# A change to a kernel

A Trainium2 kernel in raw Bass for eight cores. Each change is traced through the code before it is run; then its result is given, and at the end why.

## The inputs

From the reference program:

~~~python
D_MODEL = 1024
BATCH = 8
SEQ = 2048
DEPTH = 4
N_META = 16
EXPAND = 2
D_INNER = EXPAND * D_MODEL
POOL_WINDOWS = (2, 4, 8, 16)
N_POOL_GROUPS = len(POOL_WINDOWS)
POOL_GROUP = D_INNER // N_POOL_GROUPS
GLA_HEADS = 4
GLA_DK_TOTAL = D_INNER // 2
GLA_DK = GLA_DK_TOTAL // GLA_HEADS
GLA_DV = D_INNER // GLA_HEADS
GATE_RANK = 16
GATE_TAU = 16.0
CHUNK = 64
EPS = 1e-6
N_POOL_LAYERS = (DEPTH + 1) // 2
N_GLA_LAYERS = DEPTH // 2
GLA_IN = 2 * GLA_DK_TOTAL + 2 * D_INNER + GATE_RANK
kernel_name = "hybrid_pool_gla_meta_trunk"
def setup_inputs(seed: int = 0) -> dict:
    key = jax.random.key(seed)
    ks = jax.random.split(key, 16)
    f32 = jnp.float32
    nrm = lambda k, shape, s: jax.random.normal(k, shape, f32) * s
    return {
        "x": nrm(ks[0], (BATCH, SEQ, D_MODEL), 1.0),
        "meta": nrm(ks[1], (N_META, D_MODEL), 1.0),
        "final_norm": 1.0 + nrm(ks[2], (D_MODEL,), 0.02),
        "pool_norm": 1.0 + nrm(ks[3], (N_POOL_LAYERS, D_MODEL), 0.02),
        "pool_w_in": nrm(ks[4], (N_POOL_LAYERS, D_MODEL, 2 * D_INNER), D_MODEL ** -0.5),
        "pool_w_grp": nrm(ks[5], (N_POOL_LAYERS, N_POOL_GROUPS, POOL_GROUP, POOL_GROUP), POOL_GROUP ** -0.5),
        "pool_scale": 1.0 + nrm(ks[6], (N_POOL_LAYERS, D_INNER), 0.02),
        "pool_w_out": nrm(ks[7], (N_POOL_LAYERS, D_INNER, D_MODEL), D_INNER ** -0.5),
        "gla_norm": 1.0 + nrm(ks[8], (N_GLA_LAYERS, D_MODEL), 0.02),
        "gla_w_in": nrm(ks[9], (N_GLA_LAYERS, D_MODEL, GLA_IN), D_MODEL ** -0.5),
        "gla_w_gate2": nrm(ks[10], (N_GLA_LAYERS, GATE_RANK, GLA_DK_TOTAL), GATE_RANK ** -0.5),
        "gla_b_gate": nrm(ks[11], (N_GLA_LAYERS, GLA_DK_TOTAL), 0.1),
        "gla_head_norm": 1.0 + nrm(ks[12], (N_GLA_LAYERS, D_INNER), 0.02),
        "gla_w_out": nrm(ks[13], (N_GLA_LAYERS, D_INNER, D_MODEL), D_INNER ** -0.5),
    }
~~~

## The kernel

This version passes the check below. Parts that the changes do not touch are left out, as marked.

~~~python
from contextlib import ExitStack
import heapq
import numpy as np
import concourse.bass as bass
import concourse.mybir as mybir
from concourse.bass_utils import run_bass_kernel_spmd
F32 = mybir.dt.float32
BF16 = mybir.dt.bfloat16
AF = mybir.ActivationFunctionType
ALU = mybir.AluOpType
D = 1024
SEQ = 2048
NMETA = 16
L = SEQ + NMETA
# ... lines 15 to 19 left out
class Buf:
    __slots__ = ("name", "lw", "rd", "psum", "lo", "hi", "phase", "over")
    def __init__(self, name, psum=False, lo=None, hi=None, phase=None):
        self.name = name
        self.lw = None
        self.rd = []
        self.psum = psum
        self.lo, self.hi, self.phase = lo, hi, phase
        self.over = []
class Op:
    __slots__ = ("i", "eng", "fn", "deps", "dur", "tail", "sem", "bytes", "idx", "semval", "done", "prio", "users", "nd", "vc", "start", "lat", "port", "boost")
class Prog:
# ... lines 32 to 40 left out
        deps = {}
# ... lines 42 to 68 left out
        op.deps = deps
# ... lines 70 to 72 left out
        op.eng, op.fn, op.dur, op.tail = eng, fn, dur, tail
# ... lines 74 to 78 left out
    def op(self, eng, fn, reads, writes, dur, tail=150.0, port=False):
        o = self._new(eng, fn, reads, writes, dur, tail)
        o.port = port
        return o
    def dma(self, queue, sem, fn, reads, writes, nbytes, lat=0.0):
        op = self._new(queue, fn, reads, writes, 570.0 if queue == "pool" else 60.0, 0.0)
        op.lat = lat
        op.sem, op.bytes = sem, nbytes
        self.dsems.setdefault(sem, 0)
        return op
    def schedule(self):
# ... lines 90 to 103 left out
        def release(o):
            t = 0.0
            for d in o.deps:
                do = ops[d]
                lat = self.SEM + (self.PE_SLACK if o.eng == "pe" else 0.0)
                if do.eng == o.eng and do.sem is None:
# ... lines 110 to 117 left out
        while left:
# ... lines 119 to 149 left out
            if o.sem is None:
# ... lines 151 to 179 left out
    def place(self):
# ... lines 181 to 183 left out
        for e in ENGS:
            for o in self.order[e]:
                if o.sem is None:
                    cnt[e] += 1
                    o.idx = cnt[e]
        for o in self.seq:
            if o.sem is not None:
# ... lines 191 to 195 left out
        for o in self.seq:
            k = known[o.eng]
            waits = {}
            for d, raw in sorted(o.deps.items(), reverse=True):
                do = ops[d]
                if do.sem is None:
# ... lines 202 to 216 left out
            for key, val in waits.items():
                for d in o.deps:
                    do = ops[d]
                    dk = do.eng if do.sem is None else do.sem
# ... lines 221 to 226 left out
            if o.sem is None:
# ... lines 228 to 231 left out
            self.q[o.eng].append((waits, o))
    def emit(self, nc, E):
# ... lines 234 to 236 left out
        def replay(e, h):
            for waits, o in self.q[e]:
# ... lines 239 to 243 left out
                if o.sem is not None:
# ... lines 245 to 248 left out
        def _(h):
            replay("pe", h)
        @block.scalar
        def _(h):
            replay("act", h)
        @block.vector
        def _(h):
            replay("dve", h)
        @block.gpsimd
        def _(h):
            replay("pool", h)
        @block.sync
# ... lines 261 to 269 stand in the diff
            inv[g, t] = float(w) / min(t + 1, w)
    c[:, 256:320] = inv.reshape(1, 64)
    return c
BLOCKS = [([0, 1], 0, 144)] + [([2 * k, 2 * k + 1], 144 + 256 * (k - 1), 256) for k in range(1, 8)] + [([16], 1936, 128)]
NB = len(BLOCKS)
# ... lines 275 to 282 stand in the diff
    return 0 if i == 0 else NMETA + (i - 1) * 128
def free_n(ap):
# ... lines 285 to 288 left out
def build(n_layers=4):
    nc = bass.Bass("TRN2", target_bir_lowering=False, dynamic_dma_scratch_size=4096)
# ... lines 291 to 336 stand in the diff
        ("ke0", 6144, BF16, [128, 2, 256]), ("ke1", 7168, BF16, [128, 2, 256]),
        ("kd0", 8192, BF16, [128, 2, 2, 128]), ("kd1", 9216, BF16, [128, 2, 2, 128]),
# ... lines 339 to 343 left out
        ("sg0", 22144, F32, [128, 2, 256]), ("gs0", 22144, F32, [128, 2, 256]),
        ("sg1", 24192, F32, [128, 2, 256]), ("gs1", 24192, F32, [128, 2, 256]),
# ... lines 346 to 362 stand in the diff
    for name, lo, dtype, shape in plan:
        size = (2 if dtype == BF16 else 4) * int(np.prod(shape[1:]))
        T[name] = nc.alloc_sbuf_tensor_at(name, shape, dtype, offset=base + lo)
        b = Buf(name, lo=lo, hi=lo + size)
# ... lines 367 to 370 left out
        A[name] = b
    yTT = [nc.alloc_sbuf_tensor_at("yTT%d" % i, [128, 2, 4, 128], BF16, offset=base + 26240 + 2048 * i) for i in range(3)]
    def mm(reads, writes, lst, side=1):
        dur = 0.0
        for o_, l_, r_, st, sp_ in lst:
            dur += max(28.0, (free_n(r_) / 2.4 + 2.5) / side)
        def fn(e):
            ins = None
            for o_, l_, r_, st, sp_ in lst:
                ins = e.matmul(o_, lhsT=l_, rhs=r_, start=st, stop=sp_)
            return ins
        P.op("pe", fn, reads, writes, dur, 170.0)
    def act(reads, writes, out_, in_, func, scale=1.0, bias=0.0, psum=False):
        dur = free_n(in_) / 1.2 + (165.0 if psum else 200.0)
        for v in (scale, bias):
            if not isinstance(v, float):
                dur += 93.0
        kw = {}
        if not (isinstance(bias, float) and bias == 0.0):
            kw["bias"] = bias
        return P.op("act", lambda e: e.activation(out=out_, in_=in_, func=func, scale=scale, **kw), reads, writes, dur, 60.0)
    def dve_dur(n):
        return n / 0.96 + 150.0
    def stt(reads, writes, out_, a, s, b, op0, op1):
        P.op("dve", lambda e: e.scalar_tensor_tensor(out=out_, in0=a, scalar=s, in1=b, op0=op0, op1=op1),
             reads, writes, dve_dur(free_n(out_)) + (0.0 if isinstance(s, float) else 55.0), 40.0, not any(b_.psum for b_ in reads))
    def tt(eng, reads, writes, out_, a, b, op):
        n = free_n(out_)
        P.op(eng, lambda e: e.tensor_tensor(out=out_, in0=a, in1=b, op=op), reads, writes,
             dve_dur(n) if eng == "dve" else n * 1.95 + 180.0, 60.0, not any(b_.psum for b_ in reads))
    def copy(eng, reads, writes, out_, a):
        n = free_n(out_)
        P.op(eng, lambda e: e.tensor_copy(out=out_, in_=a), reads, writes,
             dve_dur(n) if eng == "dve" else n * 1.0 + 190.0, 60.0, eng == "pool")
    def dma(queue, sem, out_, in_, reads, writes, nbytes):
        P.dma(queue, sem, lambda q: q.dma_start(out=out_, in_=in_), reads, writes, nbytes)
    b_tri, b_iw, b_seg, b_kem, b_mtri = Buf("tri"), Buf("iw"), Buf("seg"), Buf("kem"), Buf("mtri")
    b_ones, b_eps, b_nb = Buf("ones"), Buf("eps"), Buf("nb")
# ... lines 409 to 411 left out
    P.op("pool", lambda e: e.memset(seg[:], 1.0), [], [b_seg], 600.0)
    P.op("pool", lambda e: e.memset(seg[:, :].rearrange("p (s m) -> p s m", s=4)[:, :, 0:1], 0.0), [], [b_seg], 200.0)
    def warm(k):
        mm([b_ones], [bank[0]], [(PS[0][:, 0:128], ones[:], ones[:], True, True) for _ in range(k)])
    pscale = lambda j, c: vec[:, 16 * j + c:16 * j + c + 1]
# ... lines 417 to 423 stand in the diff
        if after is not None:
            op.deps[after.i] = True
# ... lines 426 to 437 left out
        for _ in range(min(k, len(pend))):
            pend.pop(0)[1]()
    def load_unit(ui):
        if ui >= len(units):
            return
        li, u = units[ui]
        s = ui % 2
        W = Wt[s]
        if li % 2 == 0:
            if ui == 0:
# ... lines 448 to 453 stand in the diff
                          "Wi%d%d" % (p, q), Wb[s][p][2 * q:2 * q + 2])
                piece(3, 0)
# ... lines 456 to 476 left out
    def defer(k, fn):
        later.append([k, fn])
# ... lines 479 to 490 left out
    def proj_bank():
        b = projs[0][rot[0] % len(projs[0])]
        rot[0] += 1
        return b
    orot = [0]
    outs = [(4, 5, 6)]
    def out_bank():
        b = outs[0][orot[0] % len(outs[0])]
        orot[0] += 1
        return b
    statb = [7]
    def fold(ui, part):
        s = ui % 2
        W = Wt[s]
# ... lines 505 to 507 left out
        for mt in (2 * part, 2 * part + 1):
# ... lines 509 to 519 left out
    def fold_later(ui):
# ... lines 521 to 586 stand in the diff
        mm([hnTb[t_] for t_ in tiles] + [b_wglr], [bank[b]],
# ... lines 588 to 619 stand in the diff
            po = PS[b][:, 0:2 * w].rearrange("p (f m) -> p f m", f=2)
# ... lines 621 to 628 stand in the diff
        outs[0] = (4, 5, 6)
        statb[0] = 7
        for gi in range(4):
            ui = ui0 + gi
# ... lines 633 to 635 left out
            W = Wt[s]
            Wc = W[0][:, :].rearrange("p (kc n) -> p kc n", kc=8)
            Wz = W[1][:, :].rearrange("p (k kc n) -> p k kc n", k=2, kc=8)
            Wo = W[2][:, :].rearrange("p (oc n) -> p oc n", oc=4)
            def pool_block(bi, gi=gi, ui=ui, s=s, Wo=Wo, w=w, u=u, Wc=Wc, Wz=Wz):
                tiles, c0, n = BLOCKS[bi]
# ... lines 642 to 659 left out
                def uproj(ks=(0, 1)):
# ... lines 661 to 667 left out
                    for k in ks:
                        b = proj_bank()
                        pu = PS[b][:, 0:2 * n].rearrange("p (f m) -> p f m", f=2)
                        mm(rd + Wb[s][0], [bank[b]],
                           [(pu[:, f, :], Wc[:, kc, (2 * k + f) * 128:(2 * k + f + 1) * 128], hnT[:, kc, c0:c0 + n], kc == 0, kc == 7)
                            for f in range(2) for kc in range(8)])
                        for f in range(2):
                            act([bank[b], b_vec], [A[Un]], U[:, 2 * k + f, 16:16 + n], pu[:, f, :], AF.Copy,
# ... lines 676 to 682 stand in the diff
                            load_unit(ui + 2)
                    e_ = 16 + n
                    steps = {2: [], 4: [("SA", "U", 14, 1), ("SB", "SA", 16, 2)],
# ... lines 686 to 692 left out
                    if w == 2:
                        fin = "SA" if bi % 2 else "SB"
                        tt("pool", [A[Un]], [A[fin]], T[fin][:, :, 16:e_], U[:, :, 15:e_ - 1], U[:, :, 16:e_], ALU.subtract)
                        if bi == 0:
                            P.op("pool", lambda e, fin=fin: e.memset(T[fin][:, :, 16:17], 0.0), [], [A[fin]], 200.0)
                        F = T[fin]
                        stt([A[fin], A[Yn]], [A[Yn]], Y[:, :, 0:n], F[:, :, 16:e_], 0.5, Y[:, :, 0:n], ALU.mult, ALU.mult)
                        defer(LAG[w], finish)
# ... lines 701 to 718 stand in the diff
            parts = [pool_block(bi) for bi in range(NB)]
            for bi, (zproj, uproj, chain) in enumerate(parts):
                if li == 0 and gi == 0:
# ... lines 722 to 751 stand in the diff
                pump(3 if bi > 1 or ui > 0 else 0)
# ... lines 753 to 758 stand in the diff
    def gla_layer(li, ui0):
        j = li // 2
        last = li == n_layers - 1
        steps = [(hd, bi) for hd in range(4) for bi in range(NB)]
        NS = len(steps)
# ... lines 764 to 766 left out
        def offs_of(bi):
# ... lines 768 to 774 stand in the diff
            return s, [W[0][:, 0:2048].rearrange("p (kc n) -> p kc n", kc=8), W[0][:, 2048:4096].rearrange("p (kc n) -> p kc n", kc=8),
                       W[1][:, :].rearrange("p (kc n) -> p kc n", kc=8), W[2][:, :].rearrange("p (kc n) -> p kc n", kc=8),
                       W[3][:, :].rearrange("p (oc n) -> p oc n", oc=4)]
        def gates(k_):
            if k_ >= NS:
                return
            hd, bi = steps[k_]
            tiles, c0, n = BLOCKS[bi]
# ... lines 783 to 839 left out
        def v(k_):
# ... lines 841 to 844 left out
            for t_, o, m in offs_of(bi):
# ... lines 846 to 854 left out
                act([bank[b]], [A[vn]], T[vn][:, :], PS[b][:, :], AF.Copy, psum=True)
        def z(k_):
            hd, bi = steps[k_]
            s, (Wq, Wk, Wv, Wz, Wo) = weights(hd)
# ... lines 859 to 865 stand in the diff
                    gn = "gs%d" % (2 * ((bi + 1) % 2) + k)
                    gs, gsb = T[gn][:, :, :].rearrange("p a b -> p (a b)"), A[gn]
                    act([bank[b]], [gsb], gs, PS[b][:, :], AF.Exp, scale=-1.0, psum=True)
                    act([gsb], [gsb], gs, gs, AF.Ln, bias=1.0)
# ... lines 870 to 872 left out
            sz, b_sz = T["sz%d" % (k_ % 3)], A["sz%d" % (k_ % 3)]
# ... lines 874 to 884 left out
        def att(k_):
            hd, bi = steps[k_]
            tiles, c0, n = BLOCKS[bi]
            par = k_ % 2
            qe, ke, am, b_am = T["qe%d" % par], T["ke%d" % par], T["am%d" % par], A["am%d" % par]
            todo = [x for x in offs_of(bi) if not (last and x[0] == 0)]
            lhs = lambda t_, o, dc: kem[:, dc, :, :].rearrange("p a b -> p (a b)") if t_ == 0 else ke[:, dc, o:o + 128]
# ... lines 892 to 898 stand in the diff
                    tt("dve", [bank[3], b_mk], [b_am], am[:, o:o + m], PS[3][:, o:o + m], mk[:, 0:m], ALU.mult)
        def core(k_, k):
            hd, bi = steps[k_]
            t_, o, m = offs_of(bi)[k]
            par = k_ % 2
            qe, am = T["qe%d" % par], T["am%d" % par]
            b_qe, b_am = A["qe%d" % par], A["am%d" % par]
            sz, b_sz = T["sz%d" % (k_ % 3)], A["sz%d" % (k_ % 3)]
            vn = "vb%d" % (t_ % 3)
            vb = T[vn]
            yt, o2, o2s, os = T["yt"], T["o2"], T["o2s"], T["os"]
            if tok(bi):
# ... lines 911 to 914 left out
                st, b_st = T["st%d" % k], A["st%d" % k]
                P.op("act", lambda e: e.activation(out=T["sq0"][:], in_=PS[5][:, :], func=AF.Square, accum_out=st[:, 0:1]),
                     [bank[5]], [A["sq0"], b_st], 620.0, 60.0)
                act([b_st, b_eps], [b_st], st[:, 0:1], st[:, 0:1], AF.Ln, scale=1.0 / 512, bias=epsc[:, 0:1])
                act([b_st], [b_st], st[:, 0:1], st[:, 0:1], AF.Exp, scale=-0.5)
                gn = "gs%d" % (2 * ((bi + 1) % 2) + k)
# ... lines 921 to 926 stand in the diff
                po = PS[5][:, 0:4 * m].rearrange("p (f m) -> p f m", f=4)
                lst = []
                sn = ["Sb%d%d" % ((t_ + 1) % 2, dc) for dc in range(2)]
                for ec in range(4):
                    lst.append((po[:, ec, :], vb[:, ec * 128:(ec + 1) * 128], am[:, o:o + m], True, t_ == 0))
                    if t_ > 0:
                        for dc in range(2):
                            lst.append((po[:, ec, :], T[sn[dc]][:, ec * 128:(ec + 1) * 128], qe[:, dc, o:o + m], False, dc == 1))
# ... lines 935 to 947 stand in the diff
            if t_ == NT - 1:
# ... lines 949 to 966 left out
        def scale(k_):
            hd, bi = steps[k_]
            if tok(bi):
                return
            tiles, c0, n = BLOCKS[bi]
# ... lines 972 to 985 stand in the diff
        slot()
# ... lines 987 to 992 left out
        for k_, (hd, bi) in enumerate(steps):
# ... lines 994 to 996 left out
            if bi == 0:
                s = ui % 2
                for q in range(4):
                    wo = Wt[s][3][:, 1024 * q:1024 * q + 1024]
                    P.op("dve", lambda e, wo=wo, q=q, hd=hd: e.tensor_scalar(out=wo, in0=wo, scalar1=hnorm(j, hd * 4 + q), scalar2=None, op0=ALU.mult),
# ... lines 1002 to 1009 stand in the diff
            slot()
# ... lines 1011 to 1019 left out
            defer(1, lambda k_=k_: scale(k_))
            def finish(k_=k_, hd=hd, bi=bi, ui=ui):
                s, (Wq, Wk, Wv, Wz, Wo) = weights(hd)
# ... lines 1023 to 1039 stand in the diff
                fold_later(ui + 1)
            if bi == NB - 1:
                assert not pend
# ... lines 1043 to 1055 stand in the diff
    for _ in range(40):
        slot()
    P.schedule()
    P.refine()
# ... lines 1060 to 1062 left out
    for o in P.ops:
        if o.sem is not None and o.sem.startswith("out"):
# ... lines 1065 to 1073 left out
def prep_inputs(x, meta, final_norm, pool_norm, pool_w_in, pool_w_grp, pool_scale, pool_w_out,
# ... lines 1075 to 1080 left out
    for li in range(4):
        j = li // 2
        for gi in range(4):
            W = wp[4 * li + gi]
# ... lines 1085 to 1103 left out
    wglrp = np.zeros((2, 128, 8, 32), np.float32)
    wg2p = np.zeros((2, 128, 1024), np.float32)
    for j in range(2):
        vecp[:, 16 * j:16 * j + 16] = pool_scale[j].reshape(16, 128).T
        vecp[:, 32 + 16 * j:48 + 16 * j] = gla_head_norm[j].reshape(16, 128).T
        vecp[:, 64 + 8 * j:72 + 8 * j] = gla_b_gate[j].reshape(8, 128).T
        wglrp[j, :, :, 0:16] = gla_w_in[j][:, 6144:6160].reshape(8, 128, 16).transpose(1, 0, 2)
        for q in range(4):
# ... lines 1112 to 1131 stand in the diff
                             gla_norm, gla_w_in, gla_w_gate2, gla_b_gate, gla_head_norm, gla_w_out)
    if _n_layers not in _NC_CACHE:
# ... lines 1134 to 1138 left out
~~~

## The check

Each version is built for the chip and then run in the instruction-level simulator with its race detector on. The run must end, and the outputs must be finite and agree with the reference within bounds. A version can fail by a data race, a semaphore race, a deadlock, NaN or inf, wrong values, a read of memory that it has not written, or a refusal by the build. The simulator fills memory that was never written with NaN and refuses most reads of bytes that still belong to an earlier tile. The race detector takes semaphore waits and drains, with what follows from them, as order. Queue order serves between TensorE's matmuls and transposes, except in the row-tile case below; on another engine it does not order a compute instruction's write after an earlier compute instruction's read, whatever the distance. It also counts as data races, when nothing orders them, two engines on one PSUM bank and 32-partition quadrant, reads included; two matmuls from different row tiles of one tiling mode into one bank and quadrant; and two Pool instructions in which different Q7 cores both read or both write the same 16 partitions, the cores being counted from each operand's start partition. A wait on an engine's compute instruction covers its earlier compute instructions. Most reads of SBUF or PSUM bytes last written under another tensor's name are refused, padding included.

## Change 1, to the kernel above

~~~diff
--- before.py
+++ after.py
@@ -261,9 +261,10 @@
         def _(h):
             replay("sp", h)
 def host_consts():
-    c = np.zeros((128, 512), np.float32)
+    c = np.zeros((128, 384), np.float32)
     c[:, 320:336] = np.tile(np.concatenate([np.triu(np.ones((16, 16), np.float32)), np.zeros((16, 16), np.float32)]), (4, 1))
-    c[:, 0:128] = c[:, 128:256] = np.triu(np.ones((128, 128), np.float32))
+    c[:, 0:128] = np.triu(np.ones((128, 128), np.float32))
+    c[:, 128:256] = np.eye(128, dtype=np.float32)
     inv = np.ones((4, 16), np.float32)
     for g, w in enumerate(WINS):
         for t in range(16):
@@ -275,8 +276,7 @@
 BOOST = 8000.0
 LAZY = 4
 LZ = (1,)
-FT = NB - 2
-FB = NB - 2
+PEN = (1, 2, 3)
 GROUPS = (1, 3, 2, 0)
 LAG = {2: 2, 4: 2, 8: 4, 16: 4}
 def tile_col0(i):
@@ -291,46 +291,46 @@
     dt = lambda name, shape: nc.dram_tensor(name, shape, F32, kind="ExternalInput").ap()
     x = dt("x", [128, 8 * L])
     gainT = dt("gainT", [128, 40])
+    gainR = dt("gainR", [5, 1024])
     wpack = dt("wpack", [16, 128, 16384])
     vecp = dt("vecp", [128, 80])
     wglrp = dt("wglrp", [2, 128, 8 * 32])
     wg2p = dt("wg2p", [2, 128, 1024])
-    cst = dt("cst", [128, 512])
+    cst = dt("cst", [128, 384])
     out = nc.dram_tensor("out", [128, 8 * SEQ], F32, kind="ExternalOutput").ap()
     P = Prog()
     es = ExitStack()
     E = es.enter_context
     sb = lambda name, shape, dtype: E(nc.sbuf_tensor(name, shape, dtype))
     hS = sb("h", [128, 8 * L], F32)
-    hB = [hS[:, 8 * c0:8 * (c0 + n)].rearrange("p (k n) -> p k n", k=8) for _, c0, n in BLOCKS]
+    h0 = hS[:, 0:8 * BLOCKS[0][2]].rearrange("p (k n) -> p k n", k=8)
+    hT = [None] + [hS[:, 8 * c0:8 * (c0 + n)].rearrange("p (k n) -> p k n", n=D) for _, c0, n in BLOCKS[1:]]
     hnT = sb("hnT", [128, 8, L], BF16)
     Wt = [[sb("W%d%d" % (s, p), [128, 4096], BF16) for p in range(4)] for s in range(2)]
-    tri = sb("tri", [128, 256], BF16)
+    tri = sb("tri", [128, 128], BF16)
     seg = sb("seg", [128, 512], BF16)
     kem = sb("kem", [128, 2, 4, 32], BF16)
     mtri = sb("mtri", [128, 16], BF16)
     ones = sb("ones", [128, 128], BF16)
-    invw = sb("invw", [128, 64], F32)
+    invw = sb("invw", [128, 48], F32)
     vec = sb("vec", [128, 80], F32)
     nbias = sb("nbias", [128, 16], F32)
     gT = sb("gT", [128, 40], F32)
     epsc = sb("epsc", [128, 1], F32)
+    nst = sb("nst", [128, 2], F32)
     Wglr = sb("Wglr", [128, 8, 32], BF16)
     wg2 = sb("wg2", [128, 512], BF16)
     glrT = sb("glrT", [128, L], BF16)
-    sqA = sb("sqA", [128, 4, 256], F32)
-    sqh_ = [sb("sqh%d" % i, [128, 256], BF16) for i in range(2)]
-    sql_ = [sb("sql%d" % i, [128, 256], BF16) for i in range(2)]
+    gB = sb("gB", [128, D], F32)
     PS = [E(nc.psum_tensor("ps%d" % i, [128, 512], F32)) for i in range(8)]
     bank = [Buf("bank%d" % i, psum=True) for i in range(8)]
-    hb = [Buf("h%d" % i) for i in range(NB)]
+    hb = [[Buf("h%d%d" % (i, k)) for k in range(max(1, BLOCKS[i][2] // 128))] for i in range(NB)]
     hnTb = [Buf("hnT%d" % i) for i in range(NT)]
     Wb = [[[Buf("W%d%d%d" % (s, p, q)) for q in range(4)] for p in range(4)] for s in range(2)]
     b_vec, b_gT = Buf("vec"), Buf("gT")
     b_glrT = [Buf("glrT%d" % i) for i in range(NB)]
     b_wglr, b_wg2 = Buf("wglr"), [Buf("wg2a"), Buf("wg2b")]
-    b_sqA = Buf("sqA")
-    b_sqh_, b_sql_ = [Buf("sqh0"), Buf("sqh1")], [Buf("sql0"), Buf("sql1")]
+    b_gB, b_nst = Buf("gB"), [Buf("nst0"), Buf("nst1")]
     plan = [
         ("Eq", 0, F32, [128, 2, 256]), ("Ek", 2048, F32, [128, 2, 256]),
         ("qe0", 4096, BF16, [128, 2, 256]), ("qe1", 5120, BF16, [128, 2, 256]),
@@ -346,17 +346,19 @@
         ("Y0", 26240, BF16, [128, 4, 256]), ("sz0", 26240, BF16, [128, 4, 256]),
         ("Y1", 28288, BF16, [128, 4, 256]), ("sz1", 28288, BF16, [128, 4, 256]),
         ("Y2", 30336, BF16, [128, 4, 256]), ("sz2", 30336, BF16, [128, 4, 256]),
-        ("U1", 32384, F32, [128, 4, 272]), ("onesf", 0, F32, [128, 128]), ("sqT", 22144, F32, [128, 8, 128]), ("yt", 32384, F32, [128, 4, 256]),
+        ("U1", 32384, F32, [128, 4, 272]), ("onesf", 0, F32, [128, 128]), ("grow", 512, F32, [128, 1024]), ("idn", 4608, BF16, [128, 128]), ("hn2", 5120, BF16, [128, 1024]), ("hn3", 7168, BF16, [128, 1024]), ("yt", 32384, F32, [128, 4, 256]),
         ("SA", 36736, F32, [128, 4, 272]), ("o2", 36736, BF16, [128, 4, 128]), ("o2s", 37760, F32, [128, 2, 128]),
-        ("rs", 38784, F32, [128, 256]), ("os", 39808, BF16, [128, 256]), ("am0", 40320, BF16, [128, 256]),
-        ("am1", 41088, BF16, [128, 256]),
+        ("rs", 38784, F32, [128, 144]), ("os", 39360, BF16, [128, 144]), ("am0", 39648, BF16, [128, 256]),
+        ("am1", 40160, BF16, [128, 256]),
         ("gs2", 32384, F32, [128, 2, 256]), ("gs3", 34432, F32, [128, 2, 256]),
         ("sq0", 36736, BF16, [128, 512]), ("y0", 37760, BF16, [128, 512]), ("y1", 38784, BF16, [128, 512]),
-        ("st0", 40832, F32, [128, 1]), ("st1", 40864, F32, [128, 1]),
+        ("st0", 40672, F32, [128, 1]), ("st1", 40704, F32, [128, 1]),
         ("yT00", 26240, BF16, [128, 4, 128]), ("yT01", 27264, BF16, [128, 4, 128]), ("yT10", 28288, BF16, [128, 4, 128]),
-        ("yT11", 29312, BF16, [128, 4, 128]), ("yT20", 30336, BF16, [128, 4, 128]), ("yT21", 31360, BF16, [128, 4, 128]), ("Sb10", 41600, BF16, [128, 512]), ("Sb11", 42624, BF16, [128, 512]),
+        ("yT11", 29312, BF16, [128, 4, 128]), ("yT20", 30336, BF16, [128, 4, 128]), ("yT21", 31360, BF16, [128, 4, 128]), ("Sb10", 41664, BF16, [128, 512]), ("Sb11", 42688, BF16, [128, 512]),
+        ("hn0", 43712, BF16, [128, 1024]), ("hn1", 45760, BF16, [128, 1024]),
+        ("sqA", 43712, F32, [128, 4, 144]), ("sqh", 41088, BF16, [128, 144]), ("sql", 41376, BF16, [128, 144]),
     ]
-    ARENA = 43648
+    ARENA = 47808
     arena = sb("arena", [128, ARENA // 4], F32)
     base = nc.sbuf_base - ARENA
     A, T = {}, {}
@@ -417,7 +419,7 @@
     hnorm = lambda j, c: vec[:, 32 + 16 * j + c:32 + 16 * j + c + 1]
     def load_x(bi):
         tiles, c0, n = BLOCKS[bi]
-        dma("pool", "x%d" % bi, hS[:, 8 * c0:8 * (c0 + n)], x[:, 8 * c0:8 * (c0 + n)], [], [hb[bi]], 128 * 8 * n * 4)
+        dma("pool", "x%d" % bi, hS[:, 8 * c0:8 * (c0 + n)], x[:, 8 * c0:8 * (c0 + n)], [], hb[bi], 128 * 8 * n * 4)
     units = [(li, u) for li in range(n_layers) for u in range(4)]
     def wload(ui, p, c0, c1, dst, name, bufs, after=None):
         op = P.dma("pool", name, lambda q: q.dma_start(out=dst, in_=wpack[ui][:, c0:c1]), [], bufs, 128 * (c1 - c0) * 4)
@@ -448,6 +450,7 @@
                 wg_at[ui] = (Wt[1][2][:, 2048:4096], Wb[1][2][2:4])
                 load_x(0)
                 load_x(1)
+                dma("pool", "cst5", T["idn"][:], cst[:, 128:256], [], [A["idn"]], 65536)
                 wload(ui, 2, 0, 2048, wg_at[ui][0], "Wg", Wb[1][2][2:4])
                 def piece(p, q):
                     wload(ui, p, 4096 * p + 2048 * q, 4096 * p + 2048 * q + 2048, W[p][:, 2048 * q:2048 * q + 2048],
@@ -521,66 +524,72 @@
         if ui < len(units) and units[ui][0] % 2 == 0:
             for part in range(4):
                 defer(part + 1, lambda part=part: fold(ui, part))
-    def norm1(bi, eng="pool", after=None, direct=False):
-        tiles, c0, n = BLOCKS[bi]
-        hts = [hnTb[t_] for t_ in tiles]
+    def norm1(eng="pool"):
+        n = BLOCKS[0][2]
+        hts = [hnTb[0], hnTb[1]]
         m = n // 2
-        sqh, sql, b_sqh, b_sql = sqh_[bi % 2], sql_[bi % 2], b_sqh_[bi % 2], b_sql_[bi % 2]
-        hf = hnT[:, :, c0:c0 + n].bitcast(F32).rearrange("p (k a) m -> p k a m", a=2)
-        qa = sqA[:, :, 0:n].rearrange("p k (a m) -> p k a m", a=2)
-        if direct and bi == NB - 1:
-            act([hb[bi]], [A["sqT"]], T["sqT"][:], hB[bi][:, :, :], AF.Square)
-            return
-        op = act([hb[bi]], [b_sqA], sqA[:, :, 0:n], hB[bi][:, 0:4, :], AF.Square)
-        if after is not None:
-            op.deps[after.i] = True
-        act([hb[bi]], hts, hf, hB[bi][:, 4:8, :].rearrange("p k (a m) -> p k a m", a=2), AF.Square)
-        if direct:
-            return
-        tt(eng, [b_sqA] + hts, hts, hf, qa, hf, ALU.add)
+        sqA, sqh, sql = T["sqA"], T["sqh"], T["sql"]
+        hf = hnT[:, :, 0:n].bitcast(F32).rearrange("p (k a) m -> p k a m", a=2)
+        qa = sqA[:, :, :].rearrange("p k (a m) -> p k a m", a=2)
+        act(hb[0], [A["sqA"]], sqA[:, :, :], h0[:, 0:4, :], AF.Square)
+        act(hb[0], hts, hf, h0[:, 4:8, :].rearrange("p k (a m) -> p k a m", a=2), AF.Square)
+        tt(eng, [A["sqA"]] + hts, hts, hf, qa, hf, ALU.add)
         tt(eng, hts, hts, hf[:, 0:2], hf[:, 0:2], hf[:, 2:4], ALU.add)
         tt(eng, hts, hts, hf[:, 0], hf[:, 0], hf[:, 1], ALU.add)
-        sh, sl = [t_[:, 0:n].rearrange("p (a m) -> p a m", a=2) for t_ in (sqh, sql)]
-        act(hts, [b_sqh], sh, hf[:, 0], AF.Copy)
-        tt(eng, hts + [b_sqh], [b_sql], sl, hf[:, 0], sh, ALU.subtract)
-    halves = {bi: [Buf("fin0"), Buf("fin1")] for bi in (NB - 2, NB - 1)}
-    def norm2(li, bi):
-        tiles, c0, n = BLOCKS[bi]
-        hts = [hnTb[t_] for t_ in tiles]
-        k_ = bi % 2
-        sqh, sql, b_sqh, b_sql = sqh_[k_], sql_[k_], b_sqh_[k_], b_sql_[k_]
+        sh, sl = [t_[:, :].rearrange("p (a m) -> p a m", a=2) for t_ in (sqh, sql)]
+        act(hts, [A["sqh"]], sh, hf[:, 0], AF.Copy)
+        tt(eng, hts + [A["sqh"]], [A["sql"]], sl, hf[:, 0], sh, ALU.subtract)
+    def norm2(nl):
+        n = BLOCKS[0][2]
+        hts = [hnTb[0], hnTb[1]]
+        sqh, sql = T["sqh"], T["sql"]
         sbk = proj_bank() if statb[0] is None else statb[0]
-        if li == n_layers and bi >= FB:
-            hf = hnT[:, :, c0:c0 + n].bitcast(F32).rearrange("p (k a) m -> p k a m", a=2)
-            onesf = T["onesf"]
-            if bi == NB - 1:
-                mm([A["sqT"], A["onesf"]], [bank[sbk]], [(PS[sbk][:, 0:n], onesf[:], T["sqT"][:, k, :], k == 0, k == 7) for k in range(8)], 0.25)
-            else:
-                mm([b_sqA, A["onesf"]] + hts, [bank[sbk]], [(PS[sbk][:, 0:n], onesf[:], sqA[:, k, 0:n], k == 0, False) for k in range(4)]
-                   + [(PS[sbk][:, 0:n].rearrange("p (a m) -> p a m", a=2), onesf[:], hf[:, k], False, k == 3) for k in range(4)], 0.25)
-        else:
-            mm([b_sqh, b_sql, b_ones], [bank[sbk]], [(PS[sbk][:, 0:n], ones[:], sqh[:, 0:n], True, False),
-                                                     (PS[sbk][:, 0:n], ones[:], sql[:, 0:n], False, True)])
+        mm([A["sqh"], A["sql"], b_ones], [bank[sbk]], [(PS[sbk][:, 0:n], ones[:], sqh[:, 0:n], True, False),
+                                                       (PS[sbk][:, 0:n], ones[:], sql[:, 0:n], False, True)])
         r = PS[sbk][:, 0:n]
         b_rb = bank[sbk]
         act([b_rb, b_eps], [b_rb], r, r, AF.Ln, scale=1.0 / D, bias=epsc[:, 0:1], psum=True)
         act([b_rb], [b_rb], r, r, AF.Exp, scale=-0.5, psum=True)
-        if li < n_layers:
-            for kc in range(8):
-                stt([hb[bi], b_rb, b_gT], hts, hnT[:, kc, c0:c0 + n], hB[bi][:, kc, :], gT[:, li * 8 + kc:li * 8 + kc + 1], r,
-                    ALU.mult, ALU.mult)
-        else:
-            a0 = max(c0, NMETA)
-            o0 = a0 - c0
-            for kc in range(8):
-                stt([hb[bi], b_rb, b_gT], [halves[bi][kc // 4] if bi >= FT else hb[bi]], hB[bi][:, kc, o0:n], hB[bi][:, kc, o0:n], gT[:, 32 + kc:33 + kc], r[:, o0:n],
-                    ALU.mult, ALU.mult)
-                if bi >= FT and kc % 4 == 3:
-                    dma("sp", "out%d%d" % (bi, kc // 4), out[:, 8 * (a0 - NMETA):8 * (c0 + n - NMETA)].rearrange("p (k n) -> p k n", k=8)[:, kc - 3:kc + 1, :],
-                        hB[bi][:, kc - 3:kc + 1, o0:n], [halves[bi][kc // 4]], [], 128 * 4 * n * 4)
-            ov = out[:, 8 * (a0 - NMETA):8 * (c0 + n - NMETA)].rearrange("p (k n) -> p k n", k=8)
-            if bi < FT:
-                dma("sp", "out%d" % (bi % 4), ov, hB[bi][:, :, o0:n], [hb[bi]], [], 128 * 8 * n * 4)
+        o0 = 0 if nl < 4 else NMETA
+        for kc in range(8):
+            o_ = hnT[:, kc, 0:n] if nl < 4 else h0[:, kc, o0:n]
+            stt(hb[0] + [b_rb, b_gT], hts if nl < 4 else hb[0], o_, h0[:, kc, o0:n], gT[:, nl * 8 + kc:nl * 8 + kc + 1], r[:, o0:n],
+                ALU.mult, ALU.mult)
+        if nl == 4:
+            dma("sp", "out0", out[:, 0:8 * (n - NMETA)].rearrange("p (k n) -> p k n", k=8), h0[:, :, o0:n], hb[0], [], 128 * 8 * (n - NMETA) * 4)
+    nrot = [0]
+    def norm_t(nl, bi):
+        tiles, c0, n = BLOCKS[bi]
+        for k, t_ in enumerate(tiles):
+            i = nrot[0]
+            nrot[0] += 1
+            hname = "hn%d" % (i % (4 if nl == 0 else 2))
+            hn, b_hn, st, b_st = T[hname], A[hname], nst[:, i % 2:i % 2 + 1], b_nst[i % 2]
+            hk, b_hk = hT[bi][:, k, :], hb[bi][k]
+            P.op("act", lambda e, hn=hn, hk=hk, st=st: e.activation(out=hn[:, :], in_=hk, func=AF.Square, accum_out=st[:, 0:1]),
+                 [b_hk], [b_hn, b_st], 1250.0, 60.0)
+            act([b_st, b_eps], [b_st], st[:, 0:1], st[:, 0:1], AF.Ln, scale=1.0 / D, bias=epsc[:, 0:1])
+            act([b_st], [b_st], st[:, 0:1], st[:, 0:1], AF.Exp, scale=-0.5)
+            if nl == 4:
+                stt([b_hk, b_st, b_gB], [b_hk], hk, hk, st[:, 0:1], gB[:, :], ALU.mult, ALU.mult)
+                dma("sp", "out%d" % (1 + i % 4), out[:, D * (t_ - 1):D * t_], hk, [b_hk], [], 128 * D * 4)
+                continue
+            stt([b_hk, b_st, b_gB], [b_hn], hn[:, :], hk, st[:, 0:1], gB[:, :], ALU.mult, ALU.mult)
+            c = c0 + 128 * k
+            if nl == 0 and bi in PEN:
+                for g in range(2):
+                    b = out_bank()
+                    mm([b_hn, A["idn"]], [bank[b]],
+                       [(PS[b][:, 128 * q:128 * q + 128], hn[:, 512 * g + 128 * q:512 * g + 128 * q + 128], T["idn"][:, :], True, True) for q in range(4)])
+                    src = PS[b][:, :].rearrange("p (q m) -> p q m", q=4)
+                    if g:
+                        act([bank[b]], [hnTb[t_]], hnT[:, 4 * g:4 * g + 4, c:c + 128], src, AF.Copy, psum=True)
+                    else:
+                        copy("dve", [bank[b]], [hnTb[t_]], hnT[:, 4 * g:4 * g + 4, c:c + 128], src)
+            else:
+                P.dma("sp", hname, lambda q, hn=hn, c=c: q.dma_start_transpose(out=hnT[:, :, c:c + 128], in_=hn[:, :]), [b_hn], [hnTb[t_]], 400000, 200.0)
+    def gain_load(nl):
+        dma("sp", "gB", gB[:, :], gainR[nl:nl + 1, :].to_broadcast([128, D]), [], [b_gB], 128 * D * 4)
     def glr_block(bi):
         tiles, c0, n = BLOCKS[bi]
         b = proj_bank() if statb[0] is None else statb[0]
@@ -588,32 +597,35 @@
            [(PS[b][32 * q:32 * q + 32, 0:n], Wglr[:, 2 * q + e_, :], hnT[:, 2 * q + e_, c0:c0 + n], e_ == 0, e_ == 1)
             for e_ in range(2) for q in range(4)], 2)
         act([bank[b]], [b_glrT[bi]], glrT[:, c0:c0 + n], PS[b][:, 0:n], AF.Copy, psum=True)
-    def lazy(li, step, second):
-        bi = LAZY + step - second
-        if li - 1 not in LZ or not LAZY <= bi < NB:
-            return
-        if second:
-            norm2(li, bi)
-        else:
-            norm1(bi)
+    def lazy(li, step):
+        bi = LAZY + step
+        if li - 1 in LZ and bi < NB:
+            norm_t(li, bi)
     def after_block(li, bi):
         if li in LZ and bi >= LAZY:
             return
-        norm1(bi, "pool", None, li == n_layers - 1 and bi >= FB)
-        def rest():
-            norm2(li + 1 if li + 1 < n_layers else 4, bi)
-            if li + 1 < n_layers and (li + 1) % 2 == 1:
-                defer(2, lambda: glr_block(bi))
-        defer(3, rest)
+        nl = li + 1 if li + 1 < n_layers else 4
+        gated = nl < n_layers and nl % 2 == 1
+        if bi == 0:
+            norm1()
+            def rest():
+                norm2(nl)
+                if gated:
+                    defer(2, lambda: glr_block(bi))
+            defer(3, rest)
+        else:
+            norm_t(nl, bi)
+            if gated:
+                defer(4, lambda: glr_block(bi))
     def gla_consts(j):
-        dma("pool", "wglr", Wglr[:, :, :], wglrp[j].rearrange("p (kc n) -> p kc n", kc=8), [hb[NB - 1]], [b_wglr], 128 * 8 * 32 * 4)
+        dma("pool", "wglr", Wglr[:, :, :], wglrp[j].rearrange("p (kc n) -> p kc n", kc=8), hb[NB - 1], [b_wglr], 128 * 8 * 32 * 4)
         for hd in range(2):
             load_wg2(j, hd)
     def load_wg2(j, hd):
         k = hd % 2
         dma("pool", "wg2%d" % k, wg2[:, k * 256:(k + 1) * 256], wg2p[j][:, hd * 256:(hd + 1) * 256], [b_wglr], [b_wg2[k]], 128 * 1024)
-    def resid(bi, Wo, wb, y, yb, lo):
-        tiles, c0, n = BLOCKS[bi]
+    def resid(Wo, wb, y, yb, lo):
+        n = BLOCKS[0][2]
         w = n - lo
         for g in range(4):
             b = out_bank()
@@ -621,8 +633,15 @@
             mm(yb + wb, [bank[b]],
                [(po[:, f, :], Wo[:, kc, (2 * g + f) * 128:(2 * g + f + 1) * 128], y(kc), kc == 0, kc == 3)
                 for f in range(2) for kc in range(4)])
-            hh = hB[bi][:, 2 * g:2 * g + 2, lo:n]
-            tt("dve", [bank[b], hb[bi]], [hb[bi]], hh, hh, po, ALU.add)
+            hh = h0[:, 2 * g:2 * g + 2, lo:n]
+            tt("dve", [bank[b]] + hb[0], hb[0], hh, hh, po, ALU.add)
+    def resid_t(bi, Wo, wb, y, yb):
+        for k in range(len(BLOCKS[bi][0])):
+            for g in range(2):
+                b = out_bank()
+                mm(yb[k] + wb, [bank[b]], [(PS[b][:, :], y(kc, k), Wo[:, kc, 512 * g:512 * g + 512], kc == 0, kc == 3) for kc in range(4)])
+                hh = hT[bi][:, k, 512 * g:512 * g + 512]
+                tt("dve", [bank[b], hb[bi][k]], [hb[bi][k]], hh, hh, PS[b][:, :], ALU.add)
     def pool_layer(li, ui0):
         j = li // 2
         projs[0] = (0, 1, 2, 3)
@@ -676,7 +695,10 @@
                                 scale=pscale(j, u * 4 + 2 * k + f), psum=True)
                 def chain():
                     def finish():
-                        resid(bi, Wo, Wb[s][2], lambda kc: Y[:, kc, 0:n], [A[Yn]], 0)
+                        if bi == 0:
+                            resid(Wo, Wb[s][2], lambda kc: Y[:, kc, 0:n], [A[Yn]], 0)
+                        else:
+                            resid_t(bi, Wo, Wb[s][2], lambda kc, k: Y[:, kc, 128 * k:128 * k + 128], [[A[Yn]]] * 2)
                         if gi == 3:
                             after_block(li, bi)
                         if bi == NB - 1:
@@ -701,18 +723,17 @@
                         return
                     F = T[fin]
                     if bi == 0:
-                        iw = invw[:, u * 16:u * 16 + 16].unsqueeze(1).to_broadcast([128, 4, 16])
+                        iw = invw[:, u * 16 - 16:u * 16].unsqueeze(1).to_broadcast([128, 4, 16])
                         tt("dve", [A[fin], b_iw], [A[fin]], F[:, :, 16:32], F[:, :, 16:32], iw, ALU.mult)
                     stt([A[fin], A[Un]], [A[fin]], F[:, :, 16:e_], F[:, :, 16:e_], 1.0 / w, U[:, :, 16:e_], ALU.mult, ALU.subtract)
                     tt("dve", [A[fin], A[Yn]], [A[Yn]], Y[:, :, 0:n], F[:, :, 16:e_], Y[:, :, 0:n], ALU.mult)
                     defer(LAG[w], finish)
                 return zproj, uproj, chain
             if li == 0 and gi == 0:
-                norm1(0, "dve")
-                norm2(0, 0)
+                norm1("dve")
+                norm2(0)
                 warm(130)
-                norm1(1, "dve")
-                norm2(0, 1)
+                norm_t(0, 1)
                 for part in range(4):
                     fold(0, part)
             assert not [x for x in pend if x[0] == ui]
@@ -722,30 +743,26 @@
                     if bi == 0:
                         uproj()
                         P.boost = BOOST
-                        norm1(2, "dve")
+                        norm_t(0, 2)
                         P.boost = 0.0
                         slot()
                         parts[1][1]()
                         P.boost = BOOST
-                        norm2(0, 2)
-                        norm1(3)
+                        norm_t(0, 3)
                         P.boost = 0.0
                         zproj()
                     else:
                         if bi > 1:
                             uproj()
-                            if bi + 1 < NB:
-                                norm2(0, bi + 1)
                             if bi + 2 < NB:
-                                norm1(bi + 2)
+                                norm_t(0, bi + 2)
                             slot()
                         zproj()
                 else:
                     zproj()
                     slot()
                     if gi == 0:
-                        lazy(li, bi, 1)
-                        lazy(li, bi, 0)
+                        lazy(li, bi)
                     uproj()
                 slot()
                 chain()
@@ -753,6 +770,8 @@
                 if bi == 4:
                     assert len([x for x in pend if x[0] == ui + 1]) <= 4 or units[ui + 1][0] % 2
                     fold_later(ui + 1)
+                if gi == 1 and bi == 0:
+                    gain_load(li + 1)
                 if gi == 1 and bi == 0 and li + 1 < n_layers:
                     gla_consts((li + 1) // 2)
     kds = [[[Buf("kd%d%d%d" % (p_, dc, i_)) for i_ in range(2)] for dc in range(2)] for p_ in range(2)]
@@ -768,7 +787,7 @@
             tiles, c0, n = BLOCKS[bi]
             return [(t_, tile_col0(t_) - c0, NMETA if t_ == 0 else 128) for t_ in tiles]
         def tok(bi):
-            return BLOCKS[bi][2] == 256
+            return bi > 0
         def weights(hd):
             s = (ui0 + hd) % 2
             W = Wt[s]
@@ -859,7 +878,7 @@
             tiles, c0, n = BLOCKS[bi]
             rd = [hnTb[t_] for t_ in tiles]
             if tok(bi):
-                for k in range(2):
+                for k in range(len(tiles)):
                     b = proj_bank()
                     o = 128 * k
                     mm(rd + Wb[s][2], [bank[b]], [(PS[b][:, :], hnT[:, kc, c0 + o:c0 + o + 128], Wz[:, kc, :], kc == 0, kc == 7) for kc in range(8)])
@@ -892,7 +911,8 @@
             mm([A["ke%d" % par], A["qe%d" % par]] + ([b_kem] if bi == 0 else []), [bank[3]],
                [(PS[3][:, o:o + m], lhs(t_, o, dc), qe[:, dc, o:o + m], dc == 0, dc == 1) for t_, o, m in todo for dc in range(2)])
             if n == 256:
-                tt("dve", [bank[3], b_tri], [b_am], am[:, 0:n], PS[3][:, 0:n], tri[:, 0:n], ALU.mult)
+                tt("dve", [bank[3], b_tri], [b_am], am[:, 0:n].rearrange("p (t m) -> p t m", t=2), PS[3][:, 0:n].rearrange("p (t m) -> p t m", t=2),
+                   tri[:, :].unsqueeze(1).to_broadcast([128, 2, 128]), ALU.mult)
             else:
                 for t_, o, m in todo:
                     mk, b_mk = (mtri, b_mtri) if t_ == 0 else (tri, b_tri)
@@ -921,6 +941,11 @@
                 y, b_y = T["y%d" % k], A["y%d" % k]
                 stt([bank[5], b_st, A[gn]], [b_y], y[:, :], PS[5][:, :], st[:, 0:1], T[gn][:, :, :].rearrange("p a b -> p (a b)"), ALU.mult, ALU.mult)
                 yn = "yT%d%d" % (k_ % 3, k)
+                if last and k_ == NS - 1:
+                    b = proj_bank()
+                    mm([b_y, A["idn"]], [bank[b]], [(PS[b][:, 128 * q:128 * q + 128], y[:, 128 * q:128 * q + 128], T["idn"][:, :], True, True) for q in range(4)])
+                    act([bank[b]], [A[yn]], yTT[k_ % 3][:, k, :, :], PS[b][:, :].rearrange("p (q m) -> p q m", q=4), AF.Copy, psum=True)
+                    return
                 P.dma("sp", yn, lambda q: q.dma_start_transpose(out=yTT[k_ % 3][:, k, :, :], in_=y[:, :]), [b_y], [A[yn]], 131072, 200.0)
                 return
             if not (last and t_ == 0):
@@ -935,13 +960,8 @@
                 mm([A[vn], b_am, b_qe] + ([A[x] for x in sn] if t_ > 0 else []), [bank[5]], lst)
                 act([bank[5]], [A["o2"]], o2[:, :, 0:m], po, AF.Square, psum=True)
                 tt("dve", [bank[5], b_sz], [A["yt"]], yt[:, :, o:o + m], po, sz[:, :, o:o + m], ALU.mult)
-                if not (last and hd == 3 and bi >= FT):
-                    tt("pool", [A["o2"]], [A["o2s"]], o2s[:, :, 0:m], o2[:, 0:2, 0:m], o2[:, 2:4, 0:m], ALU.add)
-                    tt("pool", [A["o2s"]], [A["os"]], os[:, o:o + m], o2s[:, 0, 0:m], o2s[:, 1, 0:m], ALU.add)
-        def rowsum(k_, k):
-            hd, bi = steps[k_]
-            t_, o, m = offs_of(bi)[k]
-            mm([A["o2"], b_ones], [bank[3]], [(PS[3][:, o:o + m], ones[:], T["o2"][:, ec, 0:m], ec == 0, ec == 3) for ec in range(4)])
+                tt("pool", [A["o2"]], [A["o2s"]], o2s[:, :, 0:m], o2[:, 0:2, 0:m], o2[:, 2:4, 0:m], ALU.add)
+                tt("pool", [A["o2s"]], [A["os"]], os[:, o:o + m], o2s[:, 0, 0:m], o2s[:, 1, 0:m], ALU.add)
         def kv(k_, k):
             hd, bi = steps[k_]
             t_, o, m = offs_of(bi)[k]
@@ -972,14 +992,10 @@
             lo = NMETA if last and bi == 0 else 0
             sz, b_sz = T["sz%d" % (k_ % 3)], A["sz%d" % (k_ % 3)]
             yt, os, rs = T["yt"], T["os"], T["rs"]
-            direct = last and hd == 3 and bi >= FT
-            if direct:
-                rowsum(k_, len(tiles) - 1)
-            else:
-                mm([A["os"], b_ones], [bank[3]], [(PS[3][:, lo:n], ones[:], os[:, lo:n], True, True)])
+            mm([A["os"], b_ones], [bank[3]], [(PS[3][:, lo:n], ones[:], os[:, lo:n], True, True)])
             act([bank[3], b_eps], [A["rs"]], rs[:, lo:n], PS[3][:, lo:n], AF.Ln, scale=1.0 / 512, bias=epsc[:, 0:1], psum=True)
             act([A["rs"]], [A["rs"]], rs[:, lo:n], rs[:, lo:n], AF.Exp, scale=-0.5)
-            tt("dve" if direct and bi == NB - 1 else "pool", [A["yt"], A["rs"]], [b_sz], sz[:, :, lo:n], yt[:, :, lo:n],
+            tt("pool", [A["yt"], A["rs"]], [b_sz], sz[:, :, lo:n], yt[:, :, lo:n],
                rs[:, lo:n].unsqueeze(1).to_broadcast([128, 4, n - lo]), ALU.mult)
         gates(0)
         qk(0, 0)
@@ -1002,8 +1018,7 @@
                          [Wb[s][3][q], b_vec], [Wb[s][3][q]], 450.0, 40.0)
             slot()
             if hd == 0:
-                lazy(li, bi, 1)
-                lazy(li, bi, 0)
+                lazy(li, bi)
             att(k_)
             v(k_)
             kv(k_, 0)
@@ -1023,17 +1038,19 @@
                 n = BLOCKS[bi][2]
                 lo = NMETA if last and bi == 0 else 0
                 if tok(bi):
-                    resid(bi, Wo, Wb[s][3], lambda kc: yTT[k_ % 3][:, :, kc, :], [A["yT%d0" % (k_ % 3)], A["yT%d1" % (k_ % 3)]], 0)
+                    resid_t(bi, Wo, Wb[s][3], lambda kc, k: yTT[k_ % 3][:, k, kc, :], [[A["yT%d%d" % (k_ % 3, k)]] for k in range(2)])
                 else:
                     sz = T["sz%d" % (k_ % 3)]
-                    resid(bi, Wo, Wb[s][3], lambda kc: sz[:, kc, lo:n], [A["sz%d" % (k_ % 3)]], lo)
+                    resid(Wo, Wb[s][3], lambda kc: sz[:, kc, lo:n], [A["sz%d" % (k_ % 3)]], lo)
                 if hd == 3:
                     after_block(li, bi)
                 if bi == NB - 1:
                     load_unit(ui + 2)
             defer(4 if tok(bi) else 2, finish)
-            if last and k_ == NS - 1:
-                P.op("dve", lambda e: e.memset(T["onesf"][:], 1.0), [], [A["onesf"]], 150.0)
+            if hd == 1 and bi == 4:
+                gain_load(li + 1)
+            if last and k_ == NS - 3:
+                dma("pool", "cst5", T["idn"][:], cst[:, 128:256], [], [A["idn"]], 65536)
             pump(2)
             if bi == 4:
                 assert len([x for x in pend if x[0] == ui + 1]) <= 8
@@ -1043,13 +1060,18 @@
     P.op("act", lambda e: e.activation(out=epsc[:], in_=epsc[:], func=AF.Copy), [b_eps], [b_eps], 100.0)
     dma("sp", "gT", gT[:], gainT[:, :], [], [b_gT], 20480)
     dma("sp", "vec", vec[:], vecp[:, :], [], [b_vec], 40960)
-    dma("sp", "cst3", invw[:], cst[:, 256:320], [], [b_iw], 32768)
+    dma("sp", "cst3", invw[:], cst[:, 272:320], [], [b_iw], 24576)
+    dma("sp", "grow", T["grow"][0:1, :], gainR[0:1, :], [], [A["grow"]], 4096)
+    P.op("dve", lambda e: e.memset(T["onesf"][0:1, :], 1.0), [], [A["onesf"]], 150.0)
+    for g in range(2):
+        mm([A["onesf"], A["grow"]], [bank[4 + g]], [(PS[4 + g][:, :], T["onesf"][0:1, :], T["grow"][0:1, 512 * g:512 * g + 512], True, True)], 0.25)
+        copy("dve", [bank[4 + g]], [b_gB], gB[:, 512 * g:512 * g + 512], PS[4 + g][:, :])
     warm(140)
     load_unit(0)
-    dma("pool", "cst2", tri[:], cst[:, 0:256], [hb[NB - 1]], [b_tri], 131072)
-    dma("pool", "cst4", mtri[:], cst[:, 320:336], [hb[NB - 1]], [b_mtri], 8192)
+    dma("pool", "cst2", tri[:], cst[:, 0:128], hb[NB - 1], [b_tri], 65536)
+    dma("pool", "cst4", mtri[:], cst[:, 320:336], hb[NB - 1], [b_mtri], 8192)
     P.op("dve", lambda e: e.tensor_scalar(out=nbias[:], in0=vec[:, 64:80], scalar1=-1.0, scalar2=None, op0=ALU.mult),
-         [b_vec, hb[3]], [b_nb], 100.0)
+         [b_vec] + hb[3], [b_nb], 100.0)
     load_unit(1)
     for li in range(n_layers):
         (pool_layer if li % 2 == 0 else gla_layer)(li, 4 * li)
@@ -1112,20 +1134,21 @@
             wg2p[j, 32 * q:32 * q + 16] = gla_w_gate2[j]
     norms = [f(pool_norm)[0], f(gla_norm)[0], f(pool_norm)[1], f(gla_norm)[1], f(final_norm).reshape(-1)]
     gainT = np.concatenate([g.reshape(8, 128).T for g in norms], axis=1)
-    shared = {"gainT": np.ascontiguousarray(gainT), "cst": host_consts(),
+    shared = {"gainT": np.ascontiguousarray(gainT), "gainR": np.ascontiguousarray(np.stack([g.reshape(-1) for g in norms])), "cst": host_consts(),
               "wpack": wp, "vecp": vecp, "wglrp": wglrp.reshape(2, 128, 256), "wg2p": wg2p}
     xs, mt = f(x), f(meta)
     xr = []
     for b in range(xs.shape[0]):
-        full = np.concatenate([mt, xs[b]], axis=0).T.reshape(8, 128, L).transpose(1, 0, 2)
-        xr.append(np.ascontiguousarray(np.concatenate([full[:, :, c0:c0 + n].reshape(128, 8 * n) for _, c0, n in BLOCKS], axis=1)))
+        full = np.concatenate([mt, xs[b]], axis=0)
+        parts = [full[0:BLOCKS[0][2]].T.reshape(8, 128, -1).transpose(1, 0, 2).reshape(128, -1)]
+        parts += [full[c0:c0 + n].reshape(n // 128, 128, D).transpose(1, 0, 2).reshape(128, -1) for _, c0, n in BLOCKS[1:]]
+        xr.append(np.ascontiguousarray(np.concatenate(parts, axis=1)))
     return shared, xr
 def tokens_of(o):
-    parts = []
-    for _, c0, n in BLOCKS:
-        a, b = max(c0, NMETA) - NMETA, c0 + n - NMETA
-        parts.append(o[:, 8 * a:8 * b].reshape(128, 8, b - a))
-    return np.concatenate(parts, axis=2).transpose(2, 1, 0).reshape(SEQ, D)
+    n0 = BLOCKS[0][2] - NMETA
+    first = o[:, 0:8 * n0].reshape(128, 8, n0).transpose(2, 1, 0).reshape(n0, D)
+    rest = o[:, 8 * n0:].reshape(128, -1, D).transpose(1, 0, 2).reshape(SEQ - n0, D)
+    return np.concatenate([first, rest], axis=0)
 def kernel(x, meta, final_norm, pool_norm, pool_w_in, pool_w_grp, pool_scale, pool_w_out,
            gla_norm, gla_w_in, gla_w_gate2, gla_b_gate, gla_head_norm, gla_w_out, _n_layers=4, _cores=8):
     shared, xr = prep_inputs(x, meta, final_norm, pool_norm, pool_w_in, pool_w_grp, pool_scale, pool_w_out,
~~~

### Trace

1. Hunks in order.
- Host constants: `cst` shrinks to 384 columns; 128:256 becomes an identity; 256:320 stays `inv`.
- Constants: `FT`/`FB` go, `PEN = (1, 2, 3)` arrives.
- Tensors: `h` is feature-major in block 0 only (`h0`) and token-major elsewhere (`hT`). `tri` and `invw` shrink, `nst` and `gB` appear, `sqA/sqh/sql` move into the arena.
- Plan: `grow`, `idn`, `hn0..hn3` are new; `rs` shrinks, `os/am/st/Sb1x` move; arena 47808.
- Norms: `norm1/norm2` serve block 0, `norm_t` the rest, `gain_load` fills `gB`.
- Residuals: `resid` for block 0, `resid_t` for the rest.
- Pool layer: new finish, `invw` index, norm order.
- GLA: `tok(bi)` is `bi > 0`; the last step transposes on TensorE with `idn`; `rowsum` goes; `idn` is reloaded at `k_ == NS - 3`.
- Setup and host packing follow.

2. Space. Bytes per partition: h 66048, hnT 33024, W 65536, tri 256, seg 1024, kem 512, mtri 32, ones 256, invw 192, vec 320, nbias 64, gT 160, epsc 32 and nst 32 if padded, Wglr 512, wg2 1024, glrT 4128, gB 4096, arena 47808. The sum is 225056. 224 KiB is 229376; less the 4096 of `dynamic_dma_scratch_size` it is 225280. That leaves 224 bytes. Small constants that the builder may hold are not printed, so this is tight but not shown to overflow.

3. Arena arithmetic. `rs` 38784+576=39360, `os` +288=39648, `am0` to 40160, `am1` to 40672, `st0`/`st1` at 40672/40704. `SA` ends at 36736+4352=41088, where `sqh` begins; `sql` ends at 41664, `Sb11` at 43712, `hn1` at 47808. `sqA` 43712..46016 shares with `hn0/hn1`, and each is written before its own use. The top of the arena closes at its declared size.

4. `y1` covers 38784..39808 and now meets `os` and part of `am0`. Can `y1` destroy a live `os`? `os` is written in `core` for block 0 and read in `scale`, deferred by 1. The next iteration has a printed `slot()` ahead of `att(k_)`, which should fire it before that step's core calls. Those calls are in left-out lines, as is `slot`. For `am0`, `att` of the following even step comes an iteration later. No fault is visible here.

5. Start-up. `onesf[0:1]` and `grow[0:1]` are written before the K=1 fp32 matmuls into banks 4 and 5, two different banks of 512 fp32 each. DVE copies both halves into `gB`. The out shape is 128 x 512, one bank each. `gB` then holds gain 0 before `norm_t(0, 1)`.

6. `norm_t` shapes. Accumulating Square over 1024 elements gives the row sum; Ln with scale 1/D and Exp with -0.5 give the inverse root. `lhsT=hn[:, 128q..]`, `rhs=idn` gives features by tokens, written to `hnT[:, 4g:4g+4, c:c+128]`: right orientation. The four matmuls of a bank use disjoint columns with nothing to accumulate, so each `start` clearing written bits does no harm, as the Trainium skill's PSUM page says of packed transposes. The other path is a two-byte DMA transpose from `sp` only, so all such transposes stay on one stream, which the skill's DMA page needs.

7. Is `gB` replaced while still wanted? The pool layer loads `li + 1` at `gi == 1`, after the lazy norms of `gi == 0`. GLA loads at `hd == 1, bi == 4`, after the `hd == 0` lazies. The next users run at `gi == 3` or `hd == 3`. Values agree.

8. `invw` holds columns 272:320, groups 1..3. `u*16-16` gives 0, 16, 32 for u=1,2,3; u=0 returns through the `w == 2` branch. The index closes. Host packing of blocks 1.. puts token `c0+128k+p` on partition p, matching `hT[bi][:, k, :]`; output at `D*(t_-1)` matches `tokens_of`.

9. `idn` in layer 0. Its 256 bytes are 4608..4864. It is loaded in `load_unit(0)` and used for blocks 1, 2, 3, the last of these before chain(0). `U0` and `SB` positions are in left-out plan lines, so nothing is concluded about them.

10. `idn` again, in the last layer. NB = 9, NS = 36. The reload is emitted at the end of iteration k_=33: `dma("pool", "cst5", T["idn"][:], cst[:, 128:256]...)`. The use is in `core(35, 0)`. Which GLA names cover 4608..4864? `("qe0", 4096, BF16, [128, 2, 256])` covers 4096..5120; its row dc=1 starts at 4096+512=4608. So `idn` is exactly `qe0[:, 1, 0:128]`.

11. Is `qe0` alive between iteration 33 and 35? Step 34 has `par = k_ % 2` = 0, so it takes `qe0`. It is hd 3, bi 7, n=256, tiles at o=0 and 128. `att(34)` in iteration 34 reads `qe[:, dc, o:o + m]` with dc=1, o=0, bytes 4608..4864. This read follows the reload in program order and precedes `core(35, 0)`.

12. The writer of `qe0` for step 34 is in left-out lines, so both possibilities need testing. If it comes before the reload (queries prepared a step ahead, as `qk(0, 0)` before the loop suggests), `att(34)` reads bytes last written as `idn`. If it comes after the reload, those bytes were last written as `qe0` when `core(35, 0)` reads `T["idn"][:, :]`. One write cannot serve both reads, and there is no second reload. Dependence tracking by `lo/hi` can only enforce this order; it cannot keep both contents. Were overlap not tracked, the pair would be unordered instead.

13. Could the block be exempt? `last` is true for li=3, step 33 exists, and `todo` drops only tile 0. Block 7 holds tiles 14 and 15, so its dc=1 read stays. The conflict occurs on every run.

14. Remaining places. `core` for the last tile takes a projection bank and copies to `yTT[35 % 3]`, and `resid_t` loops over one tile only. `z` loops over `len(tiles)`. `gs2` for bi=8 meets `yt`, written only in the next head's block-0 core. None of these fails by itself.

15. Weighing. The overlap of `idn` with live `qe0` is certain on every schedule. The check refuses most reads of bytes last written under another tensor's name, so it should surface as a refused read ahead of any comparison. Wrong values are second, should ownership not be caught; a build refusal, from an unseen assertion on overlapping buffers or the 224 spare bytes, is third. The forecast is a failure at the stale-tile read in layer 3, step 34 or 35.

Verdict before the run: it reads memory that it has not written, or goes out of bounds (chance of passing: 10 in 100).

### Result

The version read memory that it had not written, or went out of bounds.

~~~text
RuntimeError: Attempt to read data for sbuf tensor qe0_45 (id: 34) accessed memory that's potentially conflicting with
  - idn_78 (line 367, 
~~~

## Trying a fix

Steps 10 to 12 found it: the refused qe0_45 (id 34) is `qe0`; idn_78 is `idn`, allocated at line 367, where the message is cut. Likely step 12's first case. One repair is to give `idn` bytes dead in both uses; beyond `st1`, 40736 to 40992 meets only `SA` among printed names.

~~~diff
--- before.py
+++ after.py
@@ -347,5 +347,5 @@
         ("Y1", 28288, BF16, [128, 4, 256]), ("sz1", 28288, BF16, [128, 4, 256]),
         ("Y2", 30336, BF16, [128, 4, 256]), ("sz2", 30336, BF16, [128, 4, 256]),
-        ("U1", 32384, F32, [128, 4, 272]), ("onesf", 0, F32, [128, 128]), ("grow", 512, F32, [128, 1024]), ("idn", 4608, BF16, [128, 128]), ("hn2", 5120, BF16, [128, 1024]), ("hn3", 7168, BF16, [128, 1024]), ("yt", 32384, F32, [128, 4, 256]),
+        ("U1", 32384, F32, [128, 4, 272]), ("onesf", 0, F32, [128, 128]), ("grow", 512, F32, [128, 1024]), ("idn", 40736, BF16, [128, 128]), ("hn2", 5120, BF16, [128, 1024]), ("hn3", 7168, BF16, [128, 1024]), ("yt", 32384, F32, [128, 4, 256]),
         ("SA", 36736, F32, [128, 4, 272]), ("o2", 36736, BF16, [128, 4, 128]), ("o2s", 37760, F32, [128, 2, 128]),
         ("rs", 38784, F32, [128, 144]), ("os", 39360, BF16, [128, 144]), ("am0", 39648, BF16, [128, 256]),
~~~

In layer 3 `SA` is dead, so the reload meets no live printed buffer. In layer 0 the last use of `idn`, in `norm_t(0, 3)`, is emitted before `chain()` first writes `SA`. The arena total stays 47808 bytes. The risks are a left-out plan entry in that range, or a later fault in the final transposed step or its output that the refused read hid. Neither is visible, so a pass is likely. Chance of passing: 83 in 100.

The patched version passed the check.

The run confirms that `idn` at 40736 no longer conflicts with `qe0`, and that the final transposed step passes; the patched version was not run on a chip. The patch cures the fault: both contents now have bytes of their own in the last layer. No part of the change is given up. In layer 0 the first write of `SA` must now follow the last transposes that read `idn`, an order that the old place did not need from `SA`.

## Why change 1 failed

The rule is the check's: most reads of bytes last written under another tensor's name are refused. Ordering two tensors that share bytes does not keep the contents of both. Before the change no `idn` existed, and the last step used no identity, so nothing was loaded into the query bytes between their write and `att`.

A chip would be harmed too (not run): in step 12's first case, which the message fits, identity values would replace tile 14's second half of the query features and spoil its scores.

The trace in hindsight. The forecast was right, by the real cause. Steps 10 and 11 decided it, and both hold: the byte match and the use of `qe0` in step 34 after the reload.

Step 12 left the time of the `qe0` write open, since its lines are left out. The message fits its first case, a write before the reload. It does not name the reading instruction; `att(34)` is likely. The doubt about space in step 2 is settled, as the build went through.

Step 4 rested on unseen `slot` and core-call lines; the patched version keeps that layout and passes. Step 9 rested on unseen plan entries; the patched version moves `idn`, so its pass says nothing of the old place in layer 0.

To carry over. When a change reloads a constant into arena bytes shared with another tensor, compute the byte overlap and, for a double-buffered tensor, the parity. Check that the reload comes after the last read of the contents then in those bytes, data prepared a step ahead included, and that nothing rewrites the bytes before the constant's last read; or give the constant bytes that are dead from each of its loads to the last read that the load serves.
